# A change to a kernel

A Trainium2 kernel in Tile. Each change is traced through the code before it is run; then its result is given, and at the end why.

## The inputs

From the reference program:

~~~python
D_MODEL = 1024
BATCH = 1
SEQ = 1024
DEPTH = 1
GLA_HEADS = 4
GLA_DK = 64
GLA_DV = 128
GLA_RANK = 16
GLA_GATE_TEMP = 16.0
GLA_CHUNK = 64
GLA_WIDTH = GLA_HEADS * GLA_DV
DIFF_HEADS = 4
DIFF_DH = 64
DIFF_DV = 2 * DIFF_DH
DIFF_WIDTH = DIFF_HEADS * DIFF_DV
Q_BLOCK = 128
MIX_WIDTH = GLA_WIDTH + DIFF_WIDTH
REL_BUCKETS = 32
REL_MAX_DIST = 128
D_FF = 2816
CONV_WIDTH = 3
N_MOD = 6
EPS = 1e-6
IN_SIZES = (
    GLA_HEADS * GLA_DK,
    GLA_HEADS * GLA_DK,
    GLA_WIDTH,
    GLA_WIDTH,
    GLA_RANK,
    GLA_RANK,
    DIFF_HEADS * 2 * DIFF_DH,
    DIFF_HEADS * 2 * DIFF_DH,
    DIFF_WIDTH,
)
IN_TOTAL = sum(IN_SIZES)
kernel_name = "hymba_gla_diffattn_convffn_encoder"
_first_inputs = setup_inputs
_narrow_inputs = setup_inputs
~~~

The reference program's inputs, by name, type and shape:

~~~text
x: float32 [1, 1024, 1024]
c: float32 [1, 1024]
positions: int32 [1, 1024]
w_ada: float32 [1, 1024, 6144]
b_ada: float32 [1, 6144]
attn_norm_w: float32 [1, 1024]
w_in: float32 [1, 1024, 3104]
gla_dec_w_fwd: float32 [1, 16, 256]
gla_dec_b_fwd: float32 [1, 256]
gla_dec_w_bwd: float32 [1, 16, 256]
gla_dec_b_bwd: float32 [1, 256]
gla_norm_w: float32 [1, 512]
diff_lambda_q1: float32 [1, 64]
diff_lambda_k1: float32 [1, 64]
diff_lambda_q2: float32 [1, 64]
diff_lambda_k2: float32 [1, 64]
diff_norm_w: float32 [1, 128]
rel_bias_table: float32 [32, 4]
w_out: float32 [1, 1024, 1024]
ffn_norm_w: float32 [1, 1024]
w_up: float32 [1, 1024, 5632]
conv_w: float32 [1, 3, 5632]
conv_b: float32 [1, 5632]
w_down: float32 [1, 2816, 1024]
final_norm_w: float32 [1024]
~~~

## The kernel

This version passes the check below. Parts that the changes do not touch are left out, as marked.

~~~python
from contextlib import ExitStack
import concourse.bass as bass
import concourse.tile as tile
from concourse import mybir
from concourse.masks import make_identity
from concourse._compat import with_exitstack
F32 = mybir.dt.float32
F32R = mybir.dt.float32r
I32 = mybir.dt.int32
AF = mybir.ActivationFunctionType
ALU = mybir.AluOpType
AX = mybir.AxisListType
PSUM = bass.MemoryType.PSUM
P = 128
L = 1024
D = 1024
KT = D // P
NTT = L // P
TH = 512
GH = 4
DK = 64
DV = 128
DIFF_DV = 128
RANK = 16
CH = 64
NCH = L // CH
DH_HEADS = 4
BUCKETS = 32
DFF = 2816
NFT = DFF // P
EPS = 1e-6
LAM_INIT = 0.2
INV_SQRT = 0.125
TEMP = 16.0
OFF_QG, OFF_KG, OFF_VG, OFF_RG = 0, 256, 512, 1024
OFF_LRF = 1536
OFF_QD, OFF_KD, OFF_VD = 1568, 2080, 2592
NREL = 2 * L - 1
PITCH = 2 * L
FAST_HEAD = P * (PITCH + 1) + PITCH
GEN0 = DH_HEADS * FAST_HEAD
GEN_BLK = P * PITCH
SK_SIZE = GEN0 + DH_HEADS * NTT * GEN_BLK
STARTS = [-(1 << 24), -90, -63, -45, -31, -22, -15, -11, -7, -6, -5, -4, -3, -2, -1, 0,
          1, 2, 3, 4, 5, 6, 7, 8, 12, 16, 23, 32, 46, 64, 91]
BUCKET_AT = [15, 14, 13, 12, 11, 10, 9, 8, 7, 6, 5, 4, 3, 2, 1, 0,
             17, 18, 19, 20, 21, 22, 23, 24, 25, 26, 27, 28, 29, 30, 31]
def run_all(gen):
    for _ in gen:
        pass
class Filler:
    def __init__(self, gens):
        self.gens = list(gens)
    def step(self, n=1):
        while n > 0 and self.gens:
            try:
                next(self.gens[0])
                n -= 1
            except StopIteration:
                self.gens.pop(0)
    def drain(self):
        while self.gens:
            self.step()
@with_exitstack
def hymba_kernel(ctx, tc, ins, bounds, out):
    nc = tc.nc
    V, S, G, T = nc.vector, nc.scalar, nc.gpsimd, nc.tensor
# ... lines 68 to 70 left out
    w_out = ins["w_out"][0]
    w_up = ins["w_up"][0]
    w_down = ins["w_down"][0]
    cp = ctx.enter_context(tc.tile_pool(name="cp", bufs=1))
    sp = ctx.enter_context(tc.tile_pool(name="sp", bufs=2))
    pp = ctx.enter_context(tc.tile_pool(name="pp", bufs=1, space=PSUM))
    hp = ctx.enter_context(tc.tile_pool(name="hp", bufs=1))
    sk_t = tc.dram_tile([SK_SIZE], F32, name="sk")
    o_d = tc.dram_tile([2, 2, 2 * GH, P, TH], F32, name="o_d")
# ... lines 80 to 87 left out
    x1_d = tc.dram_tile([NTT, P, D], F32, name="x1_d")
    g_d = tc.dram_tile([NFT, P, L], F32, name="g_d")
    N_BIG, NW, N_SCR = 38, 6, {"half": 5, "sum": 4, "c1": 1}
    PAIR = [P, 2, TH]
    def big(name, dt=F32, shape=None, tag="big"):
        return hp.tile(shape or [P, L], dt, name=name, tag="big", bufs=N_BIG)
    def half(name, dt=F32, shape=None, tag="half"):
        return sp.tile(shape or [P, TH], dt, name=name, tag=tag, bufs=N_SCR[tag])
    def raw_tile(name, shape=None):
        return big(f"raw_{name}", F32, shape or [P, 4, 256])
    def w_tile(name, which, shape):
        return sp.tile(shape, F32R, name=f"w{which}_{name}", tag=f"w{which}", bufs=NW)
    def mm_ps(name, shape=None, tag="mm"):
        return pp.tile(shape or [P, TH], F32, name=name, tag=tag, bufs=2 if tag == "mm" else 1)
    def s_ps(name):
        return pp.tile([P, L], F32, name=name, tag="S", bufs=2)
    def small(name, n=1, bufs=4):
        return sp.tile([P, n], F32, name=name, tag=name.rstrip("0123456789_"), bufs=bufs)
    tsl = lambda i: slice(i * TH, (i + 1) * TH)
    psl = lambda i: slice(i * P, (i + 1) * P)
    F, B = slice(0, DK), slice(DK, P)
    ident = cp.tile([P, P], F32, name="ident")
    make_identity(nc, ident)
    ones = cp.tile([P, P], F32, name="ones")
    G.memset(ones, 1.0)
    inv_dv = cp.tile([P, P], F32, name="inv_dv")
    G.memset(inv_dv, 1.0 / DV)
    eps_c = cp.tile([P, 1], F32, name="eps_c")
    G.memset(eps_c, EPS)
    one_c = cp.tile([P, 1], F32, name="one_c")
    G.memset(one_c, 1.0)
    NPOS = 93
    pos_a = cp.tile([NPOS, 11], I32, name="pos_a")
    pos_b = cp.tile([NPOS, 11], I32, name="pos_b")
# ... lines 122 to 130 left out
    def load_x(t):
        xt[t] = big(f"x{t}")
        nc.sync.dma_start(out=xt[t], in_=x[psl(t), :])
    def load_ada(part, jj, tile_of, qs=(0, 1)):
        t = []
        for q in qs:
            w = tile_of(f"wada{part}_{jj}_{q}")
            nc.sync.dma_start(
                out=w,
                in_=w_ada[tsl(q), part * D + jj * 256: part * D + (jj + 1) * 256]
                .rearrange("(k p) n -> p k n", p=P))
            t.append(w)
        return t
# ... lines 144 to 147 left out
    for nm, src in (("a", pos_a), ("b", pos_b)):
        part_i = cp.tile([NPOS, 11], I32, name=f"part_i{nm}")
        hi_f = cp.tile([NPOS, 11], F32, name=f"hi_f{nm}")
        lo_f = cp.tile([NPOS, 11], F32, name=f"lo_f{nm}")
        V.tensor_scalar(out=part_i, in0=src, scalar1=16, scalar2=None, op0=ALU.arith_shift_right)
        V.tensor_copy(out=hi_f, in_=part_i)
        V.tensor_scalar(out=part_i, in0=src, scalar1=65535, scalar2=None, op0=ALU.bitwise_and)
        V.tensor_copy(out=lo_f, in_=part_i)
        hi_lo.append((hi_f, lo_f))
    dpos = cp.tile([NPOS, 11], F32, name="dpos")
    dlo = cp.tile([NPOS, 11], F32, name="dlo")
    V.tensor_tensor(out=dpos, in0=hi_lo[1][0], in1=hi_lo[0][0], op=ALU.subtract)
    V.tensor_tensor(out=dlo, in0=hi_lo[1][1], in1=hi_lo[0][1], op=ALU.subtract)
    V.scalar_tensor_tensor(out=dpos, in0=dpos, scalar=65536.0, in1=dlo, op0=ALU.mult, op1=ALU.add)
    V.tensor_scalar(out=dlo, in0=dpos, scalar1=1.0, scalar2=None, op0=ALU.not_equal)
    nmis = cp.tile([NPOS, 1], F32, name="nmis")
    V.tensor_reduce(out=nmis, in_=dlo, axis=AX.X, op=ALU.max)
    mis_ps = mm_ps("mis_ps")
    T.matmul(mis_ps[0:1, 0:1], nmis, ones[0:NPOS, 0:1], start=True, stop=True)
    flag_f = cp.tile([1, 1], F32, name="flag_f")
    V.tensor_scalar(out=flag_f, in0=mis_ps[0:1, 0:1], scalar1=0.5, scalar2=None, op0=ALU.is_gt)
    flag_i = cp.tile([1, 1], I32, name="flag_i")
    V.tensor_copy(out=flag_i, in_=flag_f)
# ... lines 171 to 181 left out
    cols = cp.tile([P, 64], F32, name="cols")
    cps = mm_ps("cols_ps")
    T.transpose(cps[:, 0:64], rows1, ident[0:64, 0:64])
    V.tensor_copy(out=cols, in_=cps[:, 0:64])
    attn_w, b_ada = cols[:, 8:16], cols[:, 16:64]
    silc = cp.tile([P, 8], F32, name="silc")
    S.activation(silc, cols[:, 0:8], AF.Exp, scale=-1.0)
    V.tensor_scalar(out=silc, in0=silc, scalar1=1.0, scalar2=None, op0=ALU.add)
    V.reciprocal(out=silc, in_=silc)
    V.tensor_tensor(out=silc, in0=silc, in1=cols[:, 0:8], op=ALU.mult)
    modc = cp.tile([P, 48], F32, name="modc")
    a_at = cp.tile([P, KT], F32, name="a_at")
    a_ff = cp.tile([P, KT], F32, name="a_ff")
    sh_at, sh_ff = modc[:, 0:8], modc[:, 24:32]
    def ada_acc(part, jj, tiles):
        acc = sp.tile([P, 256], F32, name=f"acc{part}_{jj}", tag="acc", bufs=2)
        for q in range(2):
            ada_half(acc, q, tiles[q])
        return acc
    def ada_half(acc, q, tile_):
        for k in range(4 * q, 4 * q + 4):
            w = tile_[:, k % 4, :]
            if k == 0:
                V.tensor_scalar(out=acc, in0=w, scalar1=silc[:, 0:1], scalar2=None, op0=ALU.mult)
            else:
                V.scalar_tensor_tensor(out=acc, in0=w, scalar=silc[:, k:k + 1], in1=acc,
                                       op0=ALU.mult, op1=ALU.add)
    def ada_cols(part, jj, tiles, acc, tag):
        ps = mm_ps(f"ada_ps{part}_{jj}", tag=tag)
        for b in range(2):
            if acc is None:
                for k in range(KT):
                    T.matmul(ps[:, b:b + 1], tiles[k // 4][:, k % 4, psl(b)], silc[:, k:k + 1],
                             start=(k == 0), stop=(k == KT - 1))
            else:
                T.matmul(ps[:, b:b + 1], acc[:, psl(b)], ones[:, 0:1], start=True, stop=True)
        c0 = part * 8 + 2 * jj
        V.tensor_tensor(out=modc[:, c0:c0 + 2], in0=ps[:, 0:2], in1=b_ada[:, c0:c0 + 2], op=ALU.add)
    def gen_ada(items):
        halves = [(part, jj, q) for part, jj in items for q in range(2)]
        load = lambda part, jj, q: load_ada(part, jj, raw_tile, (q,))[0]
# ... lines 223 to 225 left out
        for n, (part, jj, q) in enumerate(halves):
# ... lines 227 to 229 left out
            if q == 0:
                acc = sp.tile([P, 256], F32, name=f"acc{part}_{jj}", tag="acc", bufs=2)
# ... lines 232 to 236 left out
        ada_cols(*last, "mm")
    def gate_row(part, row):
        for j in range(KT):
            ps = mm_ps(f"gate_ps{part}_{j}")
            c = part * 8 + j
            T.matmul(ps[:, 0:P], modc[:, c:c + 1].to_broadcast([P, P]), ident, start=True, stop=True)
            S.copy(out=row[:, psl(j)], in_=ps[:, 0:P])
        return row
    def rstd_of(src, name, junk=None):
        if junk is None:
            junk = big(f"junk_{name}")
        ss = small(f"ss_{name}")
        S.activation(junk, src, AF.Square, accum_out=ss)
        lv = small(f"lv_{name}")
        S.activation(lv, ss, AF.Ln, scale=1.0 / D, bias=eps_c)
        rs = small(f"rs_{name}")
        S.activation(rs, lv, AF.Exp, scale=-0.5)
        return rs, junk
    def split(dst_hi, dst_lo, src, lo_eng):
        S.copy(out=dst_hi, in_=src)
        lo_eng.tensor_tensor(out=dst_lo, in0=src, in1=dst_hi.bitcast(F32), op=ALU.subtract)
    def f32_block(xn4, j, a_col, sh_col, dst, name, tag):
        ps = mm_ps(f"{name}_ps{j}", tag=tag)
        for i in range(4):
            T.transpose(ps[:, psl(i)], xn4[i][:, psl(j)], ident)
        V.tensor_scalar(out=dst, in0=ps, scalar1=a_col[:, j:j + 1], scalar2=sh_col[:, j:j + 1],
                        op0=ALU.mult, op1=ALU.add)
    def put(cb, blk, i, src, eng):
        if i % 2 == 0:
            cb[(blk, i // 2)] = [big(f"{blk}_{c}{i}", F32R, PAIR) for c in ("hi", "lo")]
        hi, lo = cb[(blk, i // 2)]
        split(hi[:, i % 2, :], lo[:, i % 2, :], src, eng)
    def sums_1(cb, i, b11, b12, eng):
        t1 = half(f"t1_{i}")
        V.tensor_tensor(out=t1, in0=b12, in1=b11, op=ALU.subtract)
        put(cb, "t1", i, t1, eng)
    def sums_2(cb, i, b11, b12, b21, b22, engs):
        V.tensor_tensor(out=b12, in0=b22, in1=b12, op=ALU.subtract)
        put(cb, "t3", i, b12, engs[0])
        V.tensor_tensor(out=b11, in0=b12, in1=b11, op=ALU.add)
        put(cb, "t2", i, b11, engs[1])
        V.tensor_tensor(out=b21, in0=b21, in1=b11, op=ALU.subtract)
        put(cb, "t4", i, b21, engs[2])
    tags = {"n": 0, "of": ("mm", "at", "mm", "o")}
    def strassen(cb, a, name, dst, done, nat=False):
        shape = [P, 2, 256] if nat else [P, TH]
        tps = range(2 if nat else 1)
        def block(src, n):
            res = []
            for c in tps:
                hi, lo = [w_tile(f"{name}{n}_{c}", x, [P, 2, 256] if nat else [P, 4, P]) for x in ("hi", "lo")]
                split(hi, lo, src[:, 2 * c:2 * c + 2, :] if nat else src, G)
                res.append((hi, lo))
            return res
        def prod(w, b, tp, n):
            tag = tags["of"][tags["n"] % len(tags["of"])]
            tags["n"] += 1
            ps = mm_ps(f"st_{name}{n}_{tp}", shape, tag)
            if not nat:
                hi, lo = w[0]
                for i in range(4):
                    bh, bl = cb[(b, i // 2)]
                    mm3(ps, hi[:, i, :], lo[:, i, :], bh[:, i % 2, :], bl[:, i % 2, :], i == 0, i == 3)
                return ps
            for e in range(2):
                for i in range(4):
                    bh, bl = cb[(b, i // 2)]
                    hi, lo = w[i // 2]
                    ts = psl(2 * tp + e)
                    mm3(ps[:, e, :], bh[:, i % 2, ts], bl[:, i % 2, ts], hi[:, i % 2, :], lo[:, i % 2, :],
                        i == 0, i == 3)
            return ps
        add = lambda o, p, q: V.tensor_tensor(out=o, in0=p, in1=q, op=ALU.add)
        sub = lambda o, p, q: V.tensor_tensor(out=o, in0=p, in1=q, op=ALU.subtract)
        def put_out(b, th, tp, p, q):
            o = dst(b, th, tp)
            add(o, p, q)
            done(b, th, tp, o)
        (a11, a12), (a21, a22) = a
        s1, s2 = [[half(f"s{i}_{name}_{tp}", F32, shape, "sum") for tp in tps] for i in range(2)]
        w = block(a11, 1)
        for tp in tps:
            S.copy(out=s1[tp], in_=prod(w, "b11", tp, 1))
            yield
        w = block(a12, 2)
        for tp in tps:
            put_out(0, 0, tp, prod(w, "b21", tp, 2), s1[tp])
            yield
        c1 = big(f"c1_{name}", F32, [P, 4, 256]) if nat else half(f"c1_{name}", F32, [P, 4, P], "c1")
        add(c1, a21, a22)
        sub(a21, a11, a21)
        sub(a11, c1, a11)
        w = block(a11, 6)
        sub(a12, a12, a11)
        for tp in tps:
            add(s1[tp], prod(w, "t2", tp, 6), s1[tp])
            yield
        w = block(a21, 7)
        for tp in tps:
            add(s2[tp], prod(w, "t3", tp, 7), s1[tp])
            yield
        w = block(c1, 5)
        for tp in tps:
            p5 = prod(w, "t1", tp, 5)
            put_out(1, 1, tp, p5, s2[tp])
            add(s1[tp], p5, s1[tp])
            yield
        w = block(a22, 4)
        for tp in tps:
            put_out(1, 0, tp, prod(w, "t4", tp, 4), s2[tp])
            yield
        w = block(a12, 3)
        for tp in tps:
            put_out(0, 1, tp, prod(w, "b22", tp, 3), s1[tp])
            yield
    def w_chunks(pieces, name, row=None):
        raw = raw_tile(name)
        for off, ap in pieces:
            nc.sync.dma_start(out=raw[:, :, off:off + ap.shape[2]], in_=ap)
        n = max(off + ap.shape[2] for off, ap in pieces)
        res = []
        for c in range(2):
            hi = w_tile(f"{name}_{c}", "hi", [P, 2, 256])
            lo = w_tile(f"{name}_{c}", "lo", [P, 2, 256])
            split(hi[:, :, 0:n], lo[:, :, 0:n], raw[:, 2 * c:2 * c + 2, 0:n], G)
            res.append((hi, lo))
        return res
    def w_rows(ap, row, name, mul_eng):
        raw = raw_tile(name, [P, 2, TH])
        nc.sync.dma_start(out=raw, in_=ap)
        res = []
        for i in range(2):
            hi = w_tile(f"{name}_{i}", "hi", [P, TH])
            lo = w_tile(f"{name}_{i}", "lo", [P, TH])
            mul_eng.tensor_tensor(out=raw[:, i, :], in0=raw[:, i, :], in1=row, op=ALU.mult)
            split(hi, lo, raw[:, i, :], G)
            res.append((hi, lo))
        return res
    def w_in_half(ranges, q, name):
        return w_chunks([(o, w_in[tsl(q), c0:c0 + n].rearrange("(k p) n -> p k n", p=P))
                         for o, c0, n in ranges], f"{name}_{q}")
    def w_in_unit(ranges, name):
        return w_in_half(ranges, 0, name) + w_in_half(ranges, 1, name)
    def wk(chunks, k):
        hi, lo = chunks[k // 2]
        return hi[:, k % 2, :], lo[:, k % 2, :]
    def mm3(ps, wh, wl, rh, rl, first, last):
        T.matmul(ps, wh, rh, start=first, stop=False)
        T.matmul(ps, wh, rl, start=False, stop=False)
        T.matmul(ps, wl, rh, start=False, stop=last)
    GQK = lambda pr: [(0, OFF_QG + pr * P, P), (P, OFF_KG + pr * P, P)]
    def xn_in_place(t):
        junk = half(f"sqx{t}").bitcast(mybir.dt.bfloat16)
        rs, _ = rstd_of(xt[t], f"xa{t}", junk)
        V.tensor_scalar(out=xt[t], in0=xt[t], scalar1=rs, scalar2=None, op0=ALU.mult)
    hb = {}
    hf = {}
    def blk(j, th):
        return f"b{j // 4 + 1}{th + 1}"
    def h_of(j, th):
        hi, lo = hb[(blk(j, th), j % 4 // 2)]
        return hi[:, j % 2, :], lo[:, j % 2, :]
    def h_blocks(jj):
# ... lines 400 to 402 left out
        V.scalar_tensor_tensor(out=a_at[:, js], in0=modc[:, 8 + 2 * jj:10 + 2 * jj], scalar=1.0,
                               in1=attn_w[:, js], op0=ALU.add, op1=ALU.mult)
        for th in range(2):
            if jj == 0 and th == 1:
                for t in range(4, NTT):
                    xn_in_place(t)
# ... lines 409 to 413 left out
        for i in (2 * jj % 4, 2 * jj % 4 + 1):
            if jj < 2:
                sums_1(hb, i, hf[(i, 0)], hf[(i, 1)], V)
            else:
                sums_2(hb, i, hf[(i, 0)], hf[(i, 1)], hf[(i + 4, 0)], hf[(i + 4, 1)], (V, G, V))
    JJ = (0, 2, 1, 3)
    def g0_blocks(jj):
        for j in (2 * jj, 2 * jj + 1):
            hi, lo = wk(g0, j)
            for th in range(2):
                for m in range(2):
                    mm3(g0_ps[m][:, tsl(th)], hi[:, psl(m)], lo[:, psl(m)], *h_of(j, th), j == 0, j == KT - 1)
    rows2 = half("rows2")[0:17, 0:P]
    lam_r = half("lam_r", F32, [P, 4, DK], "sum")[0:1]
    tabr = cp.tile([2 * BUCKETS, DH_HEADS], F32, name="tabr")
    bnd = cp.tile([2 * BUCKETS, 2], F32, name="bnd")
    def load_smalls():
        for rs_, nm in ((slice(0, 8), "ffn_norm_w"), (slice(8, 12), "gla_norm_w"), (slice(12, 13), "diff_norm_w")):
            nc.sync.dma_start(out=rows2[rs_], in_=vec(ins[nm][0]))
        for i, nm in enumerate(("gla_dec_b_fwd", "gla_dec_b_bwd")):
            nc.sync.dma_start(out=rows2[13:17, i * DK:(i + 1) * DK], in_=ins[nm][0].rearrange("(h d) -> h d", d=DK))
        for i, nm in enumerate(("diff_lambda_q1", "diff_lambda_k1", "diff_lambda_q2", "diff_lambda_k2")):
            nc.sync.dma_start(out=lam_r[:, i, :], in_=ins[nm])
        for i in range(2):
            nc.sync.dma_start(out=tabr[i * BUCKETS:(i + 1) * BUCKETS], in_=tab_in)
        nc.sync.dma_start(out=bnd, in_=bounds)
# ... lines 440 to 464 left out
    for th in range(2):
# ... lines 466 to 470 left out
    def evac_gqk(ps, pr, which, th):
        o = half(f"gqk{pr}_{which}_{th}")
        S.copy(out=o, in_=ps)
        nc.sync.dma_start(out=gqk_d[which, pr, :, tsl(th)], in_=o)
    for th in range(2):
# ... lines 476 to 479 left out
        for th in range(2):
            evac_gqk(g0_ps[m][:, tsl(th)], 0, m, th)
    cols2 = cp.tile([P, 17], F32, name="cols2")
    cps = mm_ps("cols2_ps")
    T.transpose(cps[:, 0:17], rows2, ident[0:17, 0:17])
    V.tensor_copy(out=cols2, in_=cps[:, 0:17])
# ... lines 486 to 488 left out
        V.tensor_scalar(out=tabr, in0=tabr, scalar1=-1.0, scalar2=None, op0=ALU.mult)
        S.copy(out=tabs, in_=tabr.unsqueeze(2).to_broadcast([2 * BUCKETS, DH_HEADS, P]))
        lo_sl = slice(BUCKETS, 2 * BUCKETS)
        V.tensor_tensor(out=tabs[lo_sl],
                        in0=tabr[lo_sl].unsqueeze(2).to_broadcast([BUCKETS, DH_HEADS, P]),
                        in1=tabs[lo_sl].bitcast(F32), op=ALU.subtract)
# ... lines 495 to 517 left out
    def load_bias(h, qb):
        t = big(f"bias{h}_{qb}")
        f_off = h * FAST_HEAD + (L - 1) - P * qb
        g_off = GEN0 + (h * NTT + qb) * GEN_BLK
        off = nc.s_assert_within(f_off + gen * (g_off - f_off), 0, SK_SIZE - GEN_BLK,
                                 skip_runtime_bounds_check_because="both offsets are constants of the shapes")
        src = sk_t[bass.ds(off, GEN_BLK)].rearrange("(p r) -> p r", r=PITCH)[:, 0:L]
        nc.sync.dma_start(out=t, in_=src)
        return t
    lam_p = half("lam_p", F32, [P, 2, DK], "sum")[0:1]
    V.tensor_tensor(out=lam_p, in0=lam_r[:, 0::2, :], in1=lam_r[:, 1::2, :], op=ALU.mult)
    lam_s = cp.tile([1, 2], F32, name="lam_s")
    V.tensor_reduce(out=lam_s, in_=lam_p, axis=AX.X, op=ALU.add)
    S.activation(lam_s, lam_s, AF.Exp)
    lam_v = cp.tile([1, 1], F32, name="lam_v")
    V.scalar_tensor_tensor(out=lam_v, in0=lam_s[:, 0:1], scalar=LAM_INIT, in1=lam_s[:, 1:2],
                           op0=ALU.add, op1=ALU.subtract)
    lam_ps = mm_ps("lam_ps")
    T.matmul(lam_ps[:, 0:1], ones[0:1, :], lam_v, start=True, stop=True)
    nlam = cp.tile([P, 1], F32, name="nlam")
    V.tensor_scalar(out=nlam, in0=lam_ps[:, 0:1], scalar1=-1.0, scalar2=None, op0=ALU.mult)
    dw08 = cp.tile([P, 1], F32, name="dw08")
    V.tensor_scalar(out=dw08, in0=diff_w, scalar1=1.0 - LAM_INIT, scalar2=None, op0=ALU.mult)
    def w_in_blocks(cols, name):
        a = [[None, None], [None, None]]
        for q in range(2):
            if cols[0][1] == P:
                raw = raw_tile(f"{name}_{q}")
                halves = [raw[:, :, 0:P], raw[:, :, P:2 * P]]
            else:
                halves = [raw_tile(f"{name}_{q}{b}") for b in range(2)]
            for b, (c0, n) in enumerate(cols):
                nc.sync.dma_start(out=halves[b], in_=w_in[tsl(q), c0:c0 + n].rearrange("(k p) n -> p k n", p=P))
                a[b][q] = halves[b]
        return a
    def gen_gqk(pr):
        def done(b, th, tp, o):
            nc.sync.dma_start(out=gqk_d[b, pr, :, tsl(th)], in_=o)
        a = w_in_blocks([(OFF_QG + pr * P, P), (OFF_KG + pr * P, P)], f"gqk{pr}")
        return lambda: strassen(hb, a, f"gqk{pr}", lambda b, th, tp: half(f"gqk{pr}_{b}_{th}"), done)
# ... lines 558 to 577 left out
    def gen_gr(pr):
        def done(b, th, tp, u):
            r = half(f"gr{pr}_{b}_{th}")
            S.activation(r, u, AF.Abs)
            S.activation(r, r, AF.Exp, scale=-1.0)
            S.activation(r, r, AF.Ln, bias=one_c)
            V.scalar_tensor_tensor(out=r, in0=u, scalar=0.0, in1=r, op0=ALU.min, op1=ALU.subtract)
            S.activation(r, r, AF.Exp)
            G.tensor_tensor(out=r, in0=r, in1=u, op=ALU.mult)
            nc.sync.dma_start(out=r_d[2 * pr + b, :, tsl(th)], in_=r)
        a = w_in_blocks([(OFF_RG + pr * 256, P), (OFF_RG + pr * 256 + P, P)], f"gr{pr}")
        return lambda: strassen(hb, a, f"gr{pr}", lambda b, th, tp: half(f"gr_u{pr}_{b}_{th}"), done)
    def gen_v(off, name, done):
        a = w_in_blocks([(off, 256), (off + 256, 256)], name)
        return lambda: strassen(hb, a, name, lambda b, th, tp: half(f"{name}_{b}_{th}_{tp}", F32, [P, 2, 256]), done, True)
    def gv_done(b, th, tp, o):
        t0 = 4 * th + 2 * tp
        for i in range(2):
            nc.sync.dma_start(out=v_d[2 * b + i, :, t0:t0 + 2, :], in_=o[:, :, psl(i)])
    def vd_done(b, th, tp, o):
        nc.sync.dma_start(out=vd_d[b, th, :, 2 * tp:2 * tp + 2, :], in_=o)
    vd = {}
    kd = {}
    def load_vd(pr):
        vd[pr] = [big(f"vd{pr}_{g}", shape=[P, 4, 256]) for g in range(2)]
        for g in range(2):
            nc.sync.dma_start(out=vd[pr][g], in_=vd_d[pr, g])
    def load_k(h):
        kd[h] = [big(f"k{h}_{m}", F32R) for m in range(2)]
        for m in range(2):
            nc.sync.dma_start(out=kd[h][m].bitcast(F32), in_=k_d[h, m])
# ... lines 609 to 613 left out
        rs = half(f"rsn_{name}", tag=htag)
        S.activation(rs, ms, AF.Ln, bias=eps_c)
        S.activation(rs, rs, AF.Exp, scale=-0.5)
        V.scalar_tensor_tensor(out=rs, in0=o_ps, scalar=w_col, in1=rs, op0=ALU.mult, op1=ALU.mult)
        if r_t is not None:
            G.tensor_tensor(out=rs, in0=rs, in1=r_t, op=ALU.mult)
        hi = half(f"ohi_{name}", F32R, tag=htag)
        lo = half(f"olo_{name}", F32R, tag=htag)
# ... lines 622 to 629 left out
    def att_load(h, qb):
        if qb % 2 == 0:
            q_of[(h, qb)] = q_of[(h, qb + 1)] = q = big(f"q{h}_{qb}", F32R, [P, 4, 256])
            nc.sync.dma_start(out=q.bitcast(F32), in_=q_d[h, :, :, qb * P:qb * P + 256].rearrange("m p n -> p m n"))
        b_of[(h, qb)] = load_bias(h, qb)
# ... lines 635 to 655 left out
        V.reciprocal(out=f, in_=zs[1])
        V.scalar_tensor_tensor(out=f, in0=zs[0], scalar=nlam, in1=f, op0=ALU.mult, op1=ALU.mult)
# ... lines 658 to 672 left out
        r0 = small(f"ra_{h}_{qb}")
        V.reciprocal(out=r0, in_=zs[0])
        aT_of[(h, qb)] = (aT, r0)
    def att_out(h, qb):
        th, i = qb // 4, qb % 4
# ... lines 678 to 680 left out
        aT, r0 = aT_of.pop((h, qb))
# ... lines 682 to 684 left out
        V.tensor_scalar(out=on[:, i, :], in0=o_ps, scalar1=r0, scalar2=None, op0=ALU.mult)
        if i < 3:
            return
        junk = small(f"osq_{h}_{qb}", P, 1)
# ... lines 689 to 693 left out
        ps = mm_ps(f"oT_ps{h}_{th}", [P, 4, P], "at")
        for j in range(4):
            T.transpose(ps[:, j, :], on[:, j, :], ident)
        hi = half(f"dhi{h}_{th}", F32R, [P, 4, P], "sum")
        lo = half(f"dlo{h}_{th}", F32R, [P, 4, P], "sum")
        S.activation(hi, ps, AF.Copy, scale=dw08)
        V.scalar_tensor_tensor(out=lo, in0=ps, scalar=dw08, in1=hi.bitcast(F32), op0=ALU.mult, op1=ALU.subtract)
        nc.sync.dma_start(out=o_d[th, 0, GH + h], in_=hi.bitcast(F32).rearrange("p a b -> p (a b)"))
        nc.sync.dma_start(out=o_d[th, 1, GH + h], in_=lo.bitcast(F32).rearrange("p a b -> p (a b)"))
    dc_all = cp.tile([P, GH, NCH], F32, name="dc_all")
    dc_sh = cp.tile([P, GH, NCH], F32, name="dc_sh")
# ... lines 705 to 732 left out
        V.tensor_scalar(out=la, in0=la, scalar1=0.0, scalar2=None, op0=ALU.min)
        G.tensor_tensor(out=la, in0=la, in1=ab, op=ALU.subtract)
        yield
        V.tensor_tensor_scan(out=ab[F], data0=rm[F], data1=la[F], initial=0.0, op0=ALU.mult, op1=ALU.add)
        V.tensor_tensor_scan(out=ab[B, ::-1], data0=rm[B, ::-1], data1=la[B, ::-1], initial=0.0,
                             op0=ALU.mult, op1=ALU.add)
# ... lines 739 to 741 left out
        V.tensor_copy(out=dc_all[F, h, :], in_=eqv[F, :, CH - 1])
        V.tensor_copy(out=dc_all[B, h, :], in_=eqv[B, :, 0])
        V.tensor_copy(out=dc_sh[F, h, 1:NCH], in_=dc_all[F, h, 0:NCH - 1])
        V.tensor_copy(out=dc_sh[B, h, 0:NCH - 1], in_=dc_all[B, h, 1:NCH])
# ... lines 746 to 756 left out
    def gla_mask_consts():
# ... lines 758 to 766 left out
        mf = cp.tile([P, P], I32, name="mf")
        mb = cp.tile([P, P], I32, name="mb")
        V.tensor_copy(out=mf, in_=mf_f)
        V.tensor_copy(out=mb, in_=mb_f)
        att2 = cp.tile([P, 4, P], F32, name="att2")
        G.memset(att2, 0.0)
        return mf, mb, att2
    def gla_tile(what, h, shape=None):
        return big(f"g{what}{h}", F32, shape)
    gla_of = {}
    def gen_gla_state(h):
        k2, vt, q2 = gla_tile("k", h), gla_tile("v", h, [P, NTT, P]), gla_tile("q", h)
        nc.sync.dma_start(out=k2, in_=g2_d[h, 1])
        nc.sync.dma_start(out=vt, in_=v_d[h])
        nc.sync.dma_start(out=q2, in_=g2_d[h, 0])
        dc = dc_all[:, h, :]
        st = [gla_tile(f"s{e}", h, [P, NCH // 2, P]) for e in range(2)]
        G.memset(st[0][F, 0, :], 0.0)
        G.memset(st[1][B, NCH // 2 - 1, :], 0.0)
        q3 = gla_tile("d", h)
        G.tensor_tensor(out=q3.rearrange("p (n c) -> p n c", c=CH), in0=q2.rearrange("p (n c) -> p n c", c=CH),
                        in1=dc_sh[:, h, :].unsqueeze(2).to_broadcast([P, NCH, CH]), op=ALU.mult)
        for g in range(2):
            kn = half(f"kn{h}_{g}", shape=[P, 4, P])
            kps = mm_ps(f"kn_ps{h}_{g}", [P, 4, P])
            for i in range(4):
                T.transpose(kps[:, i, :], k2[:, psl(4 * g + i)], ident)
            S.copy(out=kn, in_=kps)
            for e in range(2):
                ups = mm_ps(f"u_ps{h}_{g}_{e}", [P, 4, P])
                es = slice(e * DK, (e + 1) * DK)
                for i in range(4):
                    T.matmul(ups[:, i, :], kn[es, i, :], vt[es, 4 * g + i, :], start=True, stop=True)
                n0 = 8 * g + e
                i1 = 3 if n0 + 7 == NCH else 4
                i0 = 1 if n0 == 0 else 0
                m0 = 4 * g + e
                S.copy(out=st[1 - e][F, m0:m0 + i1, :], in_=ups[F, 0:i1, :])
                m0 = 4 * g + e - 1 + i0
                S.copy(out=st[1 - e][B, m0:4 * g + e + 3, :], in_=ups[B, i0:4, :])
            yield
        gla_of[h] = (k2, vt, q2, q3, st)
    def gen_gla_scan(h):
        st = gla_of[h][4]
        dc = dc_all[:, h, :]
        slot = lambda half_, n: st[n % 2][half_, n // 2, :]
        for n in range(1, NCH - 1):
            m = NCH - 1 - n
            for half_, a, b, d in ((F, n, n + 1, n - 1), (B, m, m - 1, m + 1)):
                V.scalar_tensor_tensor(out=slot(half_, b), in0=slot(half_, a), scalar=dc[half_, d:d + 1],
                                       in1=slot(half_, b), op0=ALU.mult, op1=ALU.add)
            if n == NCH // 2:
                yield
        yield
    def gen_gla_out(h, gmc):
        mf, mb, att2 = gmc
        k2, vt, q2, q3, st = gla_of.pop(h)
        r_t = gla_tile("r", h)
        nc.sync.dma_start(out=r_t, in_=r_d[h])
        for th in range(2):
            pf = mm_ps(f"pf{h}_{th}", [P, 4, P])
            pb = mm_ps(f"pb{h}_{th}", [P, 4, P])
            for i in range(4):
                cs = psl(4 * th + i)
                T.matmul(pf[:, i, :], k2[F, cs], q2[F, cs], start=True, stop=True)
                T.matmul(pb[:, i, :], k2[B, cs], q2[B, cs], start=True, stop=True)
            at = att2
            V.copy_predicated(at, mf.unsqueeze(1).to_broadcast([P, 4, P]), pf)
            V.copy_predicated(at, mb.unsqueeze(1).to_broadcast([P, 4, P]), pb)
            o_ps = mm_ps(f"go{h}_{th}")
            for i in range(4):
                tt = 4 * th + i
                T.matmul(o_ps[:, psl(i)], vt[:, tt, :], at[:, i, :], start=True, stop=False)
                for e in range(2):
                    n = 2 * tt + e
                    T.matmul(o_ps[:, i * P + e * CH:i * P + (e + 1) * CH], st[n % 2][:, n // 2, :],
                             q3[:, n * CH:(n + 1) * CH], start=False, stop=(e == 1))
            head_norm(o_ps, gla_w[:, h:h + 1], h, th, r_t[:, tsl(th)], f"g{h}_{th}", "half", "mm")
            yield
    def gen_conv():
        rr = ins["conv_w"][0].rearrange("t (f p) -> (t f) p", p=P)
# ... lines 848 to 851 left out
        nc.sync.dma_start(out=rows3[1][44:88], in_=cb)
        yield
        yield
        for i in range(2):
            ps = mm_ps(f"cw_ps{i}")
            T.transpose(ps[:, 0:88], rows3[i], ident[0:88, 0:88])
            V.tensor_copy(out=cw[:, 88 * i:88 * (i + 1)], in_=ps[:, 0:88])
        yield
    cw = cp.tile([P, 176], F32, name="cw")
    def gen_pre():
        gdc = gla_decay_consts()
        for h in range(GH):
            yield from gen_gla_pre(h, gdc)
    pre = Filler([gen_pre(), gen_conv()])
    ada = Filler([gen_ada([(part, jj) for part in (2, 4, 3, 5) for jj in range(4)])])
    gqk = lambda pr: (lambda: gen_gqk(pr))
    qk = lambda h: (lambda: gen_qk(h))
    gr = lambda pr: (lambda: gen_gr(pr))
    v_ = lambda off, name, done: (lambda: gen_v(off, name, done))
    units = [(gqk(1), None, None), (qk(0), pre, 1), (qk(1), pre, 1), (qk(2), pre, 1),
             (v_(OFF_VD, "vd", vd_done), ada, 1), (v_(OFF_VG, "gv", gv_done), ada, 1),
             (qk(3), ada, 1), (gr(0), ada, 1), (gr(1), ada, 1)]
    def first_loads():
        load_vd(0)
        load_k(0)
        att_load(0, 0)
    nxt = units[0][0]()
    for n, (_, beside, steps) in enumerate(units):
        run = nxt()
        for i, _ in enumerate(run):
            if i == (9 if 4 <= n <= 5 else 2):
                after = units[n + 1][0]() if n + 1 < len(units) else first_loads()
            if n == 0 and i == 3:
                bias_tables()
            if beside is not None:
                beside.step(steps)
        nxt = after
    pre.drain()
    ada.drain()
    V.scalar_tensor_tensor(out=a_ff, in0=modc[:, 32:40], scalar=1.0, in1=ffn_w, op0=ALU.add, op1=ALU.mult)
    gmc = gla_mask_consts()
    def att_seq(seq, side):
        for i in range(len(seq) + 1):
            if i + 1 < len(seq):
                att_load(*seq[i + 1])
            if i < len(seq):
                att_probs(*seq[i])
            if i > 0:
                att_T(*seq[i - 1], False)
                side(i - 1)
                att_out(*seq[i - 1])
    h2b = {}
    h2f = {}
    def gen_wout(th):
        oh_tile = lambda n: big(n, F32R, PAIR)
        ts = range(4 * th, 4 * th + 4)
        oT = {}
        for hp2 in range(GH):
            for c in range(2):
                t = oh_tile(f"oT{th}_{hp2}_{c}")
                nc.sync.dma_start(out=t.bitcast(F32), in_=o_d[th, c, 2 * hp2:2 * hp2 + 2].rearrange("k p n -> p k n"))
                oT[(hp2, c)] = t
        x1 = {}
        for t in ts:
            x1[t] = big(f"x1_{t}")
            nc.sync.dma_start(out=x1[t], in_=x[psl(t), :])
        xn4 = []
        for kg in range(2):
            for d in range(2):
                wo = []
                for c in range(2):
                    k0 = 4 * kg + 2 * c
                    wo += w_rows(w_out[k0 * P:(k0 + 2) * P, tsl(d)].rearrange("(k p) n -> p k n", p=P),
                                 g_a[0][:, tsl(d)], f"wo{th}_{d}_{kg}_{c}", V)
                yield
                for t in ts:
                    ps = mm_ps(f"wo_ps{d}_{kg}_{t}")
                    for i in range(4):
                        k = 4 * kg + i
                        hi, lo = wo[i]
                        mm3(ps, oT[(k // 2, 0)][:, k % 2, psl(t % 4)], oT[(k // 2, 1)][:, k % 2, psl(t % 4)],
                            hi, lo, i == 0, i == 3)
                    V.tensor_tensor(out=x1[t][:, tsl(d)], in0=x1[t][:, tsl(d)], in1=ps, op=ALU.add)
                    if d == 1 and kg == 1:
                        nc.sync.dma_start(out=x1_d[t], in_=x1[t])
                        junk = half(f"sqf{t}").bitcast(mybir.dt.bfloat16)
                        rs, _ = rstd_of(x1[t], f"f{t}", junk)
                        V.tensor_scalar(out=x1[t], in0=x1[t], scalar1=rs, scalar2=None, op0=ALU.mult)
                        xn4.append(x1[t])
                    yield
        tag = lambda j: "mm" if th == 0 else "at" if j % 2 else "o"
        if th == 0:
            for j in range(KT):
                if j % 2 == 0:
                    h2f[j // 2] = big(f"h2f{j}", F32, PAIR)
                f = h2f[j // 2][:, j % 2, :]
                f32_block(xn4, j, a_ff, sh_ff, f, f"h2{th}", tag(j))
                put(h2b, f"b{j // 4 + 1}1", j % 4, f, G if j % 2 else V)
                yield
            return
        for i in range(KT // 2):
            b12, b22 = half(f"b12_{i}"), half(f"b22_{i}")
            f32_block(xn4, i, a_ff, sh_ff, b12, f"h2{th}", tag(0))
            f32_block(xn4, i + 4, a_ff, sh_ff, b22, f"h2{th}", tag(1))
            b11, b21 = h2f[i // 2][:, i % 2, :], h2f[2 + i // 2][:, i % 2, :]
            sums_1(h2b, i, b11, b12, G)
            sums_2(h2b, i, b11, b12, b21, b22, (G, V, V))
            put(h2b, "b22", i, b22, G)
    load_vd(1)
    NQ = NTT // 2
    seq = [(h, NQ * half_ + q) for half_ in range(2) for h in range(DH_HEADS) for q in range(NQ)]
    gla = Filler([gen_gla_state(0), gen_gla_scan(0), gen_gla_state(1), gen_gla_out(0, gmc), gen_gla_scan(1),
                  gen_gla_state(2), gen_gla_out(1, gmc), gen_gla_scan(2), gen_gla_state(3), gen_gla_out(2, gmc),
                  gen_gla_scan(3), gen_gla_out(3, gmc)])
    wout = Filler([gen_wout(0)])
    g_a = []
    def side(i):
        if i % 4 == 2 and i + 2 < len(seq):
            load_k(seq[i + 2][0])
        if i == 14:
            g_a.append(gate_row(2, big("g_a")))
        if i < 16:
            gla.step(2 if i % 2 else 1)
        else:
            gla.drain()
            wout.step(2)
    att_seq(seq, side)
    wout.drain()
    run_all(gen_wout(1))
    def up_load(f):
        raw = []
        for q in range(2):
            r = raw_tile(f"up{f}_{q}")
            for b in range(2):
                nc.sync.dma_start(out=r[:, :, psl(b)],
                                  in_=w_up[tsl(q), b * DFF + f * P: b * DFF + (f + 1) * P]
                                  .rearrange("(k p) n -> p k n", p=P))
            raw.append(r)
        return raw
    def up_tile(f, raw):
        a = [[raw[q][:, :, psl(b)] for q in range(2)] for b in range(2)]
        u = [big(f"u{f}_{b}") for b in range(2)]
        nxt = None
        for i, _ in enumerate(strassen(h2b, a, f"up{f}_", lambda b, th, tp: u[b][:, tsl(th)], lambda *_: None)):
            if i == 2 and f + 1 < NFT:
                nxt = up_load(f + 1)
        tt = []
        for b in (1, 0):
            ci = b * NFT + f
            t = big(f"cv{f}_{b}")
            S.activation(t, u[b], AF.Identity, scale=cw[:, 44 + ci:45 + ci], bias=cw[:, 132 + ci:133 + ci])
            V.scalar_tensor_tensor(out=t[:, 1:L], in0=u[b][:, 0:L - 1], scalar=cw[:, ci:ci + 1], in1=t[:, 1:L],
                                   op0=ALU.mult, op1=ALU.add)
            V.scalar_tensor_tensor(out=t[:, 0:L - 1], in0=u[b][:, 1:L], scalar=cw[:, 88 + ci:89 + ci],
                                   in1=t[:, 0:L - 1], op0=ALU.mult, op1=ALU.add)
            tt.append(t)
        S.activation(tt[1], tt[1], AF.Silu)
        V.tensor_tensor(out=tt[0], in0=tt[0], in1=tt[1], op=ALU.mult)
        nc.sync.dma_start(out=g_d[f], in_=tt[0])
        return nxt
    def g_tiles(f):
        ghi, glo = big(f"g_hi{f}", F32R), big(f"g_lo{f}", F32R)
        if f < 2:
            for th in range(2):
                g = half(f"g{f}_{th}")
                nc.sync.dma_start(out=g, in_=g_d[f, :, tsl(th)])
                split(ghi[:, tsl(th)], glo[:, tsl(th)], g, V)
            return ghi, glo
        g = big(f"g{f}")
        nc.sync.dma_start(out=g, in_=g_d[f])
        split(ghi, glo, g, G)
        return ghi, glo
    def down_group(fs, last):
        n = len(fs)
        for t in range(4 if not x1 else 0):
            x1.append(big(f"x1b_{t}"))
            nc.sync.dma_start(out=x1[t], in_=x1_d[t])
        gts = {f: g_tiles(f) for f in fs}
        for t in range(len(x1), NTT):
            x1.append(big(f"x1b_{t}"))
            nc.sync.dma_start(out=x1[t], in_=x1_d[t])
        if last:
            tc.keep_in_program_order(S.preload_act_table_set("natural_log_exp_and_others"))
            fin_w = big("fin_w")
            S.dma_start(out=fin_w, in_=ins["final_norm_w"].unsqueeze(0).to_broadcast([P, D]))
        for d in range(2):
            wd = []
            for c in range(n // 2):
                r0 = fs[2 * c] * P
                wd += w_rows(w_down[r0:r0 + 2 * P, tsl(d)].rearrange("(k p) n -> p k n", p=P),
                             g_f[:, tsl(d)], f"wd{fs[0]}_{d}_{c}", V)
            for t in range(NTT):
                ps = mm_ps(f"dn_ps{fs[0]}_{d}_{t}", tag=("mm", "at", "mm", "o")[t % 4])
                for i, f in enumerate(fs):
                    hi, lo = wd[i]
                    gh, gl = gts[f]
                    mm3(ps, gh[:, psl(t)], gl[:, psl(t)], hi, lo, i == 0, i == n - 1)
                V.tensor_tensor(out=x1[t][:, tsl(d)], in0=x1[t][:, tsl(d)], in1=ps, op=ALU.add)
                if last and d == 1:
                    rs, junk = rstd_of(x1[t], f"o{t}")
                    V.scalar_tensor_tensor(out=junk, in0=x1[t], scalar=rs, in1=fin_w, op0=ALU.mult, op1=ALU.mult)
                    nc.sync.dma_start(out=out[0, psl(t), :], in_=junk)
    groups = [[0, 1], [2, 3, 4, 5], [6, 7, 8, 9], [10, 11, 12, 13], [14, 15, 16, 17], [18, 19, 20, 21]]
    raw = up_load(0)
    for f in range(NFT):
        if f == NFT - 2:
            g_f = gate_row(5, big("g_f"))
        raw = up_tile(f, raw)
    x1 = []
    for fs in groups:
        down_group(fs, fs is groups[-1])
def general_bias(tc, big, cp, posr, tab_in, sk_t):
    nc = tc.nc
    V = nc.vector
    pk = big("gb_pk", I32)
    nc.sync.dma_start(out=pk, in_=posr.to_broadcast([P, L]))
    pq = cp.tile([P, NTT], I32, name="gb_pq")
# ... lines 1069 to 1072 left out
    V.tensor_scalar(out=tabb, in0=tabb, scalar1=-1.0, scalar2=None, op0=ALU.mult)
    def parts(src, i, hf, lf):
        V.tensor_scalar(out=i, in0=src, scalar1=16, scalar2=None, op0=ALU.arith_shift_right)
        V.tensor_copy(out=hf, in_=i)
        V.tensor_scalar(out=i, in0=src, scalar1=65535, scalar2=None, op0=ALU.bitwise_and)
        V.tensor_copy(out=lf, in_=i)
    kh, kl, lo, hi, w = [big(f"gb_{n}") for n in ("kh", "kl", "lo", "hi", "w")]
    bs = [big(f"gb_b{h}") for h in range(DH_HEADS)]
    parts(pk, lo.bitcast(I32), kh, kl)
    qi = cp.tile([P, NTT], I32, name="gb_qi")
    qh = cp.tile([P, NTT], F32, name="gb_qh")
    ql = cp.tile([P, NTT], F32, name="gb_ql")
    parts(pq, qi, qh, ql)
    for qb in range(NTT):
        V.tensor_scalar(out=lo, in0=kl, scalar1=ql[:, qb:qb + 1], scalar2=None, op0=ALU.subtract)
        V.tensor_scalar(out=hi, in0=kh, scalar1=qh[:, qb:qb + 1], scalar2=None, op0=ALU.subtract)
        V.tensor_scalar(out=w, in0=lo, scalar1=0.0, scalar2=None, op0=ALU.is_lt)
        V.scalar_tensor_tensor(out=lo, in0=w, scalar=65536.0, in1=lo, op0=ALU.mult, op1=ALU.add)
        V.tensor_tensor(out=hi, in0=hi, in1=w, op=ALU.subtract)
        V.tensor_scalar(out=w, in0=hi, scalar1=32767.5, scalar2=None, op0=ALU.is_gt)
        V.scalar_tensor_tensor(out=hi, in0=w, scalar=-65536.0, in1=hi, op0=ALU.mult, op1=ALU.add)
        V.tensor_scalar(out=w, in0=hi, scalar1=-32768.5, scalar2=None, op0=ALU.is_lt)
        V.scalar_tensor_tensor(out=hi, in0=w, scalar=65536.0, in1=hi, op0=ALU.mult, op1=ALU.add)
        V.scalar_tensor_tensor(out=hi, in0=hi, scalar=65536.0, in1=lo, op0=ALU.mult, op1=ALU.add)
        m = w.bitcast(I32)
        for h in range(DH_HEADS):
            V.tensor_copy(out=bs[h], in_=tabb[:, BUCKET_AT[0], h:h + 1].to_broadcast([P, L]))
        for i in range(1, len(STARTS)):
            V.tensor_scalar(out=m, in0=hi, scalar1=STARTS[i] - 0.5, scalar2=None, op0=ALU.is_gt)
            for h in range(DH_HEADS):
# ... lines 1103 to 1107 left out
_INS = ["x", "c", "positions", "w_ada", "b_ada", "attn_norm_w", "w_in", "gla_dec_w_fwd", "gla_dec_b_fwd",
        "gla_dec_w_bwd", "gla_dec_b_bwd", "gla_norm_w", "diff_lambda_q1", "diff_lambda_k1", "diff_lambda_q2",
        "diff_lambda_k2", "diff_norm_w", "rel_bias_table", "w_out", "ffn_norm_w", "w_up", "conv_w", "conv_b",
        "w_down", "final_norm_w"]
def bucket_bounds():
    import numpy as np
    b = np.zeros((2 * BUCKETS, 2), np.float32)
    b[:, 0] = 1e9
    b[:, 1] = 1e9
    for i, (s, k) in enumerate(zip(STARTS, BUCKET_AT)):
        e = STARTS[i + 1] if i + 1 < len(STARTS) else 1 << 24
        for r in (0, BUCKETS):
            b[r + k] = (s - 0.5, e - 0.5)
    return b
def kernel(**inputs):
    import numpy as _np
    import concourse.bacc as _bacc
    from concourse import mybir as _mybir
    from concourse.bass_utils import run_bass_kernel_spmd as _run
    nc = _bacc.Bacc("TRN2", target_bir_lowering=False, num_devices=1)
    arrays, aps = {}, {}
    for name in _INS:
        a = _np.ascontiguousarray(inputs[name])
        arrays[f"in_{name}_dram"] = a
        aps[name] = nc.dram_tensor(f"in_{name}_dram", a.shape, _mybir.dt.from_np(a.dtype), kind="ExternalInput").ap()
    bnd = bucket_bounds()
    arrays["in_bounds_dram"] = bnd
    b_ap = nc.dram_tensor("in_bounds_dram", bnd.shape, _mybir.dt.from_np(bnd.dtype), kind="ExternalInput").ap()
    o_ap = nc.dram_tensor("out_0_dram", (1, L, D), F32, kind="ExternalOutput").ap()
# ... lines 1137 to 1141 left out
~~~

## The check

Each version is built for the chip and then run in the instruction-level simulator with its race detector on. The run must end, and the outputs must be finite and agree with the reference within bounds. A version can fail by a data race, a semaphore race, a deadlock, NaN or inf, wrong values, a read of memory that it has not written, or a refusal by the build. The simulator fills memory that was never written with NaN and refuses most reads of bytes that still belong to an earlier tile. Tile gives a tile its slot at its first write; tiles of one tag take their slots in the order in which the code first writes them, while other ready work may be reordered; a deadlock over slots is found when the kernel is built. The race detector takes semaphore waits and drains, with what follows from them, as order. Queue order serves between TensorE's matmuls and transposes, except in the row-tile case below; on another engine it does not order a compute instruction's write after an earlier compute instruction's read, whatever the distance. It also counts as data races, when nothing orders them, two engines on one PSUM bank and 32-partition quadrant, reads included; two matmuls from different row tiles of one tiling mode into one bank and quadrant; and two Pool instructions in which different Q7 cores both read or both write the same 16 partitions, the cores being counted from each operand's start partition. A wait on an engine's compute instruction covers its earlier compute instructions. Most reads of SBUF or PSUM bytes last written under another tensor's name are refused, padding included.

## Change 1, to the kernel above

~~~diff
--- before.py
+++ after.py
@@ -361,9 +361,11 @@
             split(hi[:, :, 0:n], lo[:, :, 0:n], raw[:, 2 * c:2 * c + 2, 0:n], G)
             res.append((hi, lo))
         return res
-    def w_rows(ap, row, name, mul_eng):
+    def rows_load(ap, name):
         raw = raw_tile(name, [P, 2, TH])
-        nc.sync.dma_start(out=raw, in_=ap)
+        nc.sync.dma_start(out=raw, in_=ap.rearrange("(k p) n -> p k n", p=P))
+        return raw
+    def rows_split(raw, row, name, mul_eng):
         res = []
         for i in range(2):
             hi = w_tile(f"{name}_{i}", "hi", [P, TH])
@@ -905,40 +907,45 @@
     def gen_wout(th):
         oh_tile = lambda n: big(n, F32R, PAIR)
         ts = range(4 * th, 4 * th + 4)
-        oT = {}
-        for hp2 in range(GH):
-            for c in range(2):
-                t = oh_tile(f"oT{th}_{hp2}_{c}")
-                nc.sync.dma_start(out=t.bitcast(F32), in_=o_d[th, c, 2 * hp2:2 * hp2 + 2].rearrange("k p n -> p k n"))
-                oT[(hp2, c)] = t
+        parts = [(kg, d) for kg in range(2) for d in range(2)]
+        def load(kg, d):
+            return [rows_load(w_out[k * P:(k + 2) * P, tsl(d)], f"wo{th}_{d}_{k}") for k in (4 * kg, 4 * kg + 2)]
+        raws = load(*parts[0])
         x1 = {}
         for t in ts:
             x1[t] = big(f"x1_{t}")
             nc.sync.dma_start(out=x1[t], in_=x[psl(t), :])
+        yield
         xn4 = []
-        for kg in range(2):
-            for d in range(2):
-                wo = []
-                for c in range(2):
-                    k0 = 4 * kg + 2 * c
-                    wo += w_rows(w_out[k0 * P:(k0 + 2) * P, tsl(d)].rearrange("(k p) n -> p k n", p=P),
-                                 g_a[0][:, tsl(d)], f"wo{th}_{d}_{kg}_{c}", V)
+        for n, (kg, d) in enumerate(parts):
+            if d == 0:
+                oT = {}
+                for hp2 in (2 * kg, 2 * kg + 1):
+                    for c in range(2):
+                        oT[(hp2, c)] = t = oh_tile(f"oT{th}_{hp2}_{c}")
+                        nc.sync.dma_start(out=t.bitcast(F32),
+                                          in_=o_d[th, c, 2 * hp2:2 * hp2 + 2].rearrange("k p n -> p k n"))
+            wo = []
+            for c in range(2):
+                wo += rows_split(raws[c], g_a[0][:, tsl(d)], f"wo{th}_{d}_{kg}_{c}", V)
+            if n + 1 < len(parts):
+                raws = load(*parts[n + 1])
+            yield
+            for t in ts:
+                ps = mm_ps(f"wo_ps{d}_{kg}_{t}")
+                for i in range(4):
+                    k = 4 * kg + i
+                    hi, lo = wo[i]
+                    mm3(ps, oT[(k // 2, 0)][:, k % 2, psl(t % 4)], oT[(k // 2, 1)][:, k % 2, psl(t % 4)],
+                        hi, lo, i == 0, i == 3)
+                V.tensor_tensor(out=x1[t][:, tsl(d)], in0=x1[t][:, tsl(d)], in1=ps, op=ALU.add)
+                if d == 1 and kg == 1:
+                    nc.sync.dma_start(out=x1_d[t], in_=x1[t])
+                    junk = half(f"sqf{t}").bitcast(mybir.dt.bfloat16)
+                    rs, _ = rstd_of(x1[t], f"f{t}", junk)
+                    V.tensor_scalar(out=x1[t], in0=x1[t], scalar1=rs, scalar2=None, op0=ALU.mult)
+                    xn4.append(x1[t])
                 yield
-                for t in ts:
-                    ps = mm_ps(f"wo_ps{d}_{kg}_{t}")
-                    for i in range(4):
-                        k = 4 * kg + i
-                        hi, lo = wo[i]
-                        mm3(ps, oT[(k // 2, 0)][:, k % 2, psl(t % 4)], oT[(k // 2, 1)][:, k % 2, psl(t % 4)],
-                            hi, lo, i == 0, i == 3)
-                    V.tensor_tensor(out=x1[t][:, tsl(d)], in0=x1[t][:, tsl(d)], in1=ps, op=ALU.add)
-                    if d == 1 and kg == 1:
-                        nc.sync.dma_start(out=x1_d[t], in_=x1[t])
-                        junk = half(f"sqf{t}").bitcast(mybir.dt.bfloat16)
-                        rs, _ = rstd_of(x1[t], f"f{t}", junk)
-                        V.tensor_scalar(out=x1[t], in0=x1[t], scalar1=rs, scalar2=None, op0=ALU.mult)
-                        xn4.append(x1[t])
-                    yield
         tag = lambda j: "mm" if th == 0 else "at" if j % 2 else "o"
         if th == 0:
             for j in range(KT):
@@ -957,6 +964,7 @@
             sums_1(h2b, i, b11, b12, G)
             sums_2(h2b, i, b11, b12, b21, b22, (G, V, V))
             put(h2b, "b22", i, b22, G)
+            yield
     load_vd(1)
     NQ = NTT // 2
     seq = [(h, NQ * half_ + q) for half_ in range(2) for h in range(DH_HEADS) for q in range(NQ)]
@@ -964,20 +972,25 @@
                   gen_gla_state(2), gen_gla_out(1, gmc), gen_gla_scan(2), gen_gla_state(3), gen_gla_out(2, gmc),
                   gen_gla_scan(3), gen_gla_out(3, gmc)])
     wout = Filler([gen_wout(0)])
+    wout1 = Filler([gen_wout(1)])
     g_a = []
     def side(i):
         if i % 4 == 2 and i + 2 < len(seq):
             load_k(seq[i + 2][0])
-        if i == 14:
+        if i == 12:
             g_a.append(gate_row(2, big("g_a")))
         if i < 16:
-            gla.step(2 if i % 2 else 1)
-        else:
+            gla.step(2)
+        if i == 14:
+            wout.step(1)
+        if i >= 16:
             gla.drain()
-            wout.step(2)
+            wout.step(WS)
+            if not wout.gens and i >= 26:
+                wout1.step(2)
+    WS = 3
     att_seq(seq, side)
     wout.drain()
-    run_all(gen_wout(1))
     def up_load(f):
         raw = []
         for q in range(2):
@@ -988,13 +1001,10 @@
                                   .rearrange("(k p) n -> p k n", p=P))
             raw.append(r)
         return raw
-    def up_tile(f, raw):
+    def gen_up(f, raw):
         a = [[raw[q][:, :, psl(b)] for q in range(2)] for b in range(2)]
         u = [big(f"u{f}_{b}") for b in range(2)]
-        nxt = None
-        for i, _ in enumerate(strassen(h2b, a, f"up{f}_", lambda b, th, tp: u[b][:, tsl(th)], lambda *_: None)):
-            if i == 2 and f + 1 < NFT:
-                nxt = up_load(f + 1)
+        yield from strassen(h2b, a, f"up{f}_", lambda b, th, tp: u[b][:, tsl(th)], lambda *_: None)
         tt = []
         for b in (1, 0):
             ci = b * NFT + f
@@ -1008,7 +1018,7 @@
         S.activation(tt[1], tt[1], AF.Silu)
         V.tensor_tensor(out=tt[0], in0=tt[0], in1=tt[1], op=ALU.mult)
         nc.sync.dma_start(out=g_d[f], in_=tt[0])
-        return nxt
+        yield
     def g_tiles(f):
         ghi, glo = big(f"g_hi{f}", F32R), big(f"g_lo{f}", F32R)
         if f < 2:
@@ -1038,8 +1048,8 @@
             wd = []
             for c in range(n // 2):
                 r0 = fs[2 * c] * P
-                wd += w_rows(w_down[r0:r0 + 2 * P, tsl(d)].rearrange("(k p) n -> p k n", p=P),
-                             g_f[:, tsl(d)], f"wd{fs[0]}_{d}_{c}", V)
+                nm = f"wd{fs[0]}_{d}_{c}"
+                wd += rows_split(rows_load(w_down[r0:r0 + 2 * P, tsl(d)], nm), g_f[:, tsl(d)], nm, V)
             for t in range(NTT):
                 ps = mm_ps(f"dn_ps{fs[0]}_{d}_{t}", tag=("mm", "at", "mm", "o")[t % 4])
                 for i, f in enumerate(fs):
@@ -1052,11 +1062,20 @@
                     V.scalar_tensor_tensor(out=junk, in0=x1[t], scalar=rs, in1=fin_w, op0=ALU.mult, op1=ALU.mult)
                     nc.sync.dma_start(out=out[0, psl(t), :], in_=junk)
     groups = [[0, 1], [2, 3, 4, 5], [6, 7, 8, 9], [10, 11, 12, 13], [14, 15, 16, 17], [18, 19, 20, 21]]
-    raw = up_load(0)
+    ups = [Filler([gen_up(f, up_load(f))]) for f in range(2)]
+    first = [ups[0], ups[0], ups[1], ups[1]]
+    while wout1.gens:
+        wout1.step(1)
+        if h2b.get(("t4", 0)) is not None and first:
+            first.pop(0).step(1)
     for f in range(NFT):
         if f == NFT - 2:
             g_f = gate_row(5, big("g_f"))
-        raw = up_tile(f, raw)
+        up = ups[f]
+        up.step(2)
+        if f + 1 == len(ups) and f + 1 < NFT:
+            ups.append(Filler([gen_up(f + 1, up_load(f + 1))]))
+        up.drain()
     x1 = []
     for fs in groups:
         down_group(fs, fs is groups[-1])
~~~

### Trace

1. Hunks in order.
 - `w_rows` is split into `rows_load` (a "big" raw plus its DMA) and `rows_split` ("whi"/"wlo" tiles).
 - `gen_wout` loads w_out one part ahead, gains a yield after the x1 loads, and now loads `oT` per `kg` (4 tiles rather than 8) from `o_d`.
 - The `th == 1` tail of `gen_wout` yields once per `i`.
 - `side` gates at 12, steps gla by 2, steps wout once at 14 and by `WS` = 3 from 16, and steps `wout1` by 2 from 26.
 - `up_tile` becomes the generator `gen_up`.
 - `down_group` uses the two new helpers.
 - The final loop mixes `wout1` with two early up generators, touching "big", "sum", "whi"/"wlo" and PSUM tags mm/at/o.

2. Helper shapes. `rows_load` gets `w_out[k*P:(k+2)*P, tsl(d)]`, which is [256, 512]. `rearrange("(k p) n -> p k n", p=P)` gives [128, 2, 512], equal to the raw tile. The k values `(4*kg, 4*kg+2)` give the same rows as the old `k0`. `rows_split` multiplies `raw[:, i, :]` by a [128, 512] row. In `down_group` the first `rows_load` argument is [256, 512] too. This closes on `return raw` feeding `rows_split(raws[c], ...)`. `raws` is read for part n before `raws = load(*parts[n + 1])` rebinds it.

3. Does `g_a[0]` exist when first used? It is appended in `side(12)`. The wout step in `side(14)` runs only up to the new yield, which loads raws and x1. The first `rows_split` comes at `side(16)`. The name exists and `gate_row` has written all eight column blocks.

4. Yields of `gen_wout(0)`. There is one after x1. Each of the four parts yields 1 + 4 = 5, making 21. The KT loop adds 8, making 29. `side(14)` consumes 1. `side(16)` to `side(24)` consume 9 × 3 = 27, making 28. `side(25)` takes the 29th, then StopIteration pops the generator. So `not wout.gens` holds at i = 26.

5. Does `gen_wout(0)` read `o_d[0]` after its writes? GLA entries 0..3 come through `gla`, and `gla.drain()` runs in `side(16)` before `wout.step(WS)`. Part n = 2 (kg = 1) reads entries 4..7 on its 12th yield. Step 1 is at 14, and steps 2-4, 5-7, 8-10 and 11-13 are at 16, 17, 18 and 19, so the load is issued in `side(19)`. Head 3 with th = 0 is seq index 15, and its `att_out` precedes `side(16)`. The first half closes.

6. Same question for `gen_wout(1)`. `wout1.step(2)` runs at i = 26, 27, 28, 29, 30 and 31, six calls and 12 steps. Step 1 is the x1 yield, steps 2-6 are part 0, and steps 7-11 are part 1. Parts 0 and 1 have kg = 0, so hp2 is (0, 1), entries 0..3 of `o_d[1]`, which are GLA and already drained. Step 12 is the second step of `side(31)`. It resumes into n = 2 with (kg, d) = (1, 0), where `d == 0` holds and hp2 is (2, 3). The DMAs `in_=o_d[th, c, 2 * hp2:2 * hp2 + 2]` therefore read entries 4..5 and 6..7 of `o_d[1]`, before yield 12.

7. Who writes entry 7 of `o_d[1]`? `seq` iterates half_, h, q, so index 31 is (3, 7). In `att_out`, th = 7 // 4 = 1 and i = 3, so it passes `if i < 3: return` and reaches `nc.sync.dma_start(out=o_d[th, 0, GH + h], ...)` with GH + h = 7, likewise for c = 1. Earlier calls for head 3 in this half (indices 28 to 30) return before the store. Entries 4, 5 and 6 are stored at indices 19, 23 and 27, ahead of `side(31)`.

8. Which comes first in the trace? `att_seq` in its last trip (i = 32) runs `att_T(*seq[i - 1], False)`, then `side(i - 1)`, then `att_out(*seq[i - 1])`. So `side(31)` issues the loads of `o_d[1, c, 6:8]` and only afterwards does `att_out(3, 7)` store entry 7. Dependencies follow program order: the later store waits for the earlier load, not the reverse. Nothing else in the printed code writes `o_d[1, :, 7]`. In the old code `run_all(gen_wout(1))` followed the whole of `att_seq`, and that ordering went with the removed line. The load therefore takes 2 × 128 × 512 DRAM words that were never written, on every schedule.

9. Where do those bytes go? `oT[(3, 0)]` and `oT[(3, 1)]` second halves are stationary operands of `mm3` for k = 7 in parts 2 and 3. They feed all four row tiles of th = 1, then `x1_d` and the h2 blocks. NaN fill would spread widely if the read were allowed.

10. Early up products. The `while` loop gates on `h2b.get(("t4", 0))`, true after i = 0 of the tail. The four early steps use b11 and b21 only, both put by `gen_wout(0)`. The t blocks are first used by `up.step(2)` in the main loop, after `wout1` is empty. This closes.

11. "big" slots in the tail. At i = 2: 8 (b11, b21), 20 (t1..t4, b22), 2 of `h2f`, 4 xn4, 4 up raws and `u0_0` make 39 against 38. Must the 39th wait on something behind it? The xn4 tiles are last read by the transposes of i = 3, which need only PSUM tags at/o and "half" tiles. Those can run ahead, freeing four slots. No cycle there.

12. Main loop slots. At f = 0 there are 28 blocks, 4 raws, 2 u of f = 0, `u1_0` and 2 cv, which is 37. At f = 20, with g_f, 28 + 4 + 2 + 2 + 1 = 37. "sum" holds at most s1 of both units plus one s2, three of four. `ups` appends f + 1 only when `f + 1 == len(ups)`, so each tile is built once. These close.

13. Slots during attention at i = 26..31 include tiles from `att_probs` and `att_T`, which are partly left out, so that total cannot be formed. The printed tiles alone leave some room.

14. Weighing. The certain fault is the load of `o_d[1, c, 7]` in `side(31)` ahead of its only store in `att_out(3, 7)`. It is tracked as a write after a read, so it is ordered and is not a race. The forecast is a read of never-written memory. NaN on the way is the nearest alternative label, and a slot deadlock in the unseen attention tiles is only possible.

Verdict before the run: it reads memory that it has not written, or goes out of bounds (chance of passing: 4 in 100).

### Result

The version produced NaN or inf.

~~~text
NonfiniteError: o_d_70 has 65536 nan elements, 50%
~~~

## Trying a fix

Steps 6 to 8 found it. The message's 65536 NaNs are 128 × 512, entry 7; that is 50% of one two-entry load from `o_d`. `wout1` must stop after its eleventh step until `att_out(3, 7)` has stored that entry, so `side(31)` may step it once only.

~~~diff
--- before.py
+++ after.py
@@ -988,5 +988,5 @@
             wout.step(WS)
             if not wout.gens and i >= 26:
-                wout1.step(2)
+                wout1.step(2 if i < 31 else 1)
     WS = 3
     att_seq(seq, side)
~~~

Five double steps and one single step make 11, the last yield of part 1. The `while wout1.gens` loop issues the `kg` = 1 loads after `att_out(3, 7)`, so they wait for its stores. Four up raws now take "big" slots ahead of the four late `oT` tiles, within 38 by the printed tiles. The tail's 39th tile still waits only on work that can run ahead. Later code has not been exercised; a pass is likely. Chance of passing: 88 in 100.

The patched version passed the check.

The pass bears out the cause: with eleven `wout1` steps traced inside `att_seq`, the `o_d` read is clean, and the later code also passes this check. The patched version was not run on a chip. The patch cures the fault and keeps the rest of the change. It moves one step, the start of part 2, out of `side(31)` into the `while wout1.gens` loop. The run proves no other hunk singly.

## Why change 1 failed

The deciding rule is Tile's: dependencies follow program order, so a store traced after a load is ordered behind it and cannot supply its bytes. The simulator fills unwritten memory with NaN. The old `run_all(gen_wout(1))` after `att_seq` protected this. A chip would load whatever that DRAM held and feed it to the matmuls: real harm (not run).

The trace in hindsight. Steps 6 to 8 decided it, and they hold. Step 14 put a report of unwritten memory first and NaN second; the run shows the NaN form of this same read. Step 13 left the attention-time slot total open because it rests on left-out lines of `att_probs` and `att_T`. The build produced a program, and the patched version keeps the same tail and passes, so a slot deadlock, which step 11 ruled out for the tail and step 14 left possible for the attention tiles, occurred in neither.

To carry over. When a generator is moved from after a loop to inside it, count its steps to the last trip and check that each load it issues comes, in program order, after the store that fills the bytes, including the store of that same trip.
